# A change to a kernel

A Trainium2 kernel in raw Bass. Each change is traced through the code before it is run; then its result is given, and at the end why.

## The inputs

From the reference program:

~~~python
D_MODEL = 1024
BATCH = 1
SEQ = 512
DEPTH = 1
HEAD_DIM = 64
FOX_HEADS = 8
SB_HEADS = 4
POOL_GROUPS = 4
POOL_WINDOWS = (2, 4, 8, 16)
POOL_GROUP_DIM = 64
FOX_W = FOX_HEADS * HEAD_DIM
SB_W = SB_HEADS * HEAD_DIM
POOL_W = POOL_GROUPS * POOL_GROUP_DIM
D_MIX = FOX_W + POOL_W + SB_W
Q_BLOCK = 128
EPS = 1e-6
NEG = -1e30
IN_SPLITS = (
    FOX_W, FOX_W, FOX_W, FOX_W,
    FOX_HEADS,
    POOL_W, POOL_W,
    SB_W, SB_W, SB_W, SB_W,
)
D_IN = sum(IN_SPLITS)
PLE_DIM = 256
MIX_WIDTH = D_MODEL
ATTN_WIDTH = MIX_WIDTH // 2
CONV_WIDTH = MIX_WIDTH - ATTN_WIDTH
V_DIM = 64
NOPE_DIM = 64
ROPE_DIM = 32
N_ATTN_HEADS = ATTN_WIDTH // V_DIM
Q_RANK = D_MODEL // 4
KV_RANK = D_MODEL // 4
N_CONV_GROUPS = 8
CONV_K = 3
IN_COLS = Q_RANK + KV_RANK + ROPE_DIM + 3 * CONV_WIDTH
D_FF = ((8 * D_MODEL // 3 + 255) // 256) * 256
ROPE_THETA = 10000.0
_drawn_inputs = setup_inputs
def setup_inputs(seed=0):
    out = dict(first_inputs(seed))
    for name, value in second_inputs(seed + 1).items():
        if name != "x":
            out[name + "_2"] = value
    return out
def setup_inputs(seed=0):
    import zlib
    import numpy as np
    out = dict(_drawn_inputs(seed))
    spreads = {}
    factors = {'norm_g': 3.305,
     'q_norm_g': 31.107,
     'k_norm_g': 28.742,
     'pool_scale': 21.964,
     'ple_norm_2': 121.162,
     'mix_pre_norm_2': 8.0,
     'q_norm_2': 8.0,
     'kv_norm_2': 8.0,
     'attn_group_norm_2': 64.0,
     'conv_group_norm_2': 64.0,
     'mix_post_norm_2': 61.913,
     'ffn_pre_norm_2': 45.378,
     'ffn_post_norm_2': 63.124}
    for name, (base, spread) in spreads.items():
        noise = np.random.default_rng([zlib.crc32(name.encode()), seed]).standard_normal(out[name].shape)
        drawn = base * np.exp(spread * noise) if base else spread * noise
        out[name] = __import__('jax').numpy.asarray(drawn.astype(out[name].dtype))
    for name, factor in factors.items():
        out[name] = (out[name] * factor).astype(out[name].dtype)
    return out
~~~

## The kernel

This version passes the check below. Parts that the changes do not touch are left out, as marked.

~~~python
from contextlib import ExitStack
import numpy as np
import concourse.bass as bass
from concourse import mybir
P = 128
F32 = mybir.dt.float32
F32R = mybir.dt.float32r
BF16 = mybir.dt.bfloat16
I32 = mybir.dt.int32
ALU = mybir.AluOpType
ACT = mybir.ActivationFunctionType
AX_X = mybir.AxisListType.X
LOG_EXP = "natural_log_exp_and_others"
S, D = 512, 1024
T = S // P
KD = D // P
HD = 64
# ... lines 18 to 24 left out
FF = 2816
NF = FF // P
# ... lines 27 to 29 left out
WINDOWS = (2, 4, 8, 16)
# ... lines 31 to 38 left out
CHUNKS = (("fq", 4), ("fv", 4), ("fk", 4), ("sf", 3), ("pg", 2), ("px", 2), ("fg", 4), ("sg", 2), ("sq", 2),
          ("sk", 2), ("out1", 8), ("lq", 3), ("lkv", 2), ("conv", 12), ("uq", 2), ("uk", 1), ("uv", 1),
          ("out2c", 4), ("out2a", 4), ("ple", 2), ("ffn", 2 * NF), ("down", NF), ("pgate", 8))
CH, NCH = {}, 0
for _name, _n in CHUNKS:
    CH[_name] = NCH
# ... lines 45 to 55 left out
def psum_tiles():
    tiles = {}
# ... lines 58 to 92 left out
    for k, bank in ((6, 7), (7, 3)):
        tiles["h2", k] = (bank, "dve", None)
    for half in range(2):
        tiles["h2_last", half] = (4 + half, "dve", None)
    group("lq", (0, 1, 2, 3), "act", ("lq", 2))
    group("lkv", (4, 5, 6, 7), "act", ("lkv", 1))
    tiles["R2", 0] = (3, "dve", None)
    n = 0
    for j in range(4):
        for i, name in enumerate(("c", "xv", "b")):
            tiles[name, j] = (n % 8, "dve", CH["conv"] + 3 * j + i)
            n += 1
        for i in range(4 if j == 1 else 0):
            tiles["latT", i] = (n % 8, "act" if i else "dve", None)
            n += 1
        if j == 1:
            tiles["krT", 0] = (n % 8, "act", None)
            n += 1
    for t in range(T):
        for g in range(2):
            tiles["uq", t, g] = ((2 * t + g + 1) % 8, "act", CH["uq"] + 1 if (t, g) == (T - 1, 1) else None)
    for i in range(4):
        tiles["uk", i] = (1 + i, "act", CH["uk"] if i == 3 else None)
    tiles["ssc", 0] = (7, "dve", None)
    group("uv", (5, 6, 0, 3), "act", ("uv", 0))
    for i in range(MLA_H):
        tiles["q2T", i] = ((2, 1, 0, 4, 5, 6, 3, 7)[i], "act", None)
    for g in range(2):
        for t in range(T):
            tiles["out2c", g, t] = (SIDE[t % 2], "act", CH["out2c"] + 2 * g + 1 if t == T - 1 else None)
    for t, g in OUT2_ORDER:
        tiles["out2a", t, g] = (((5, 7), (0, 1), (2, 3), (4, 6))[t][g], "dve",
                                CH["out2a"] + 2 * g + 1 if t == T - 1 else None)
        if (t, g) == (0, 1):
            tiles["ssa", 0] = (2, "dve", None)
    for t in range(T):
        for g in range(2):
            tiles["ple", g, t] = (2 * (t % 2) + g, "act", CH["ple"] + g if t == T - 1 else None)
        if t % 2:
            for j in range(KD // 2):
# ... lines 133 to 147 stand in the diff
    tiles["pgate", 1, T - 1] = (7, "act", None)
    tiles["pgate", 2, T - 1] = (0, "act", CH["pgate"] + 7)
    return tiles
def tile_counts(tiles):
    full, drained, before, out = 0, {"act": 0, "dve": 0, "dve_last": 0}, {}, {}
    for key, (bank, drainer, chunk) in tiles.items():
        if chunk is None:
            full += 1
        drained[drainer] += 1
        own = (drainer, drained[drainer])
        out[key] = (bank, ("tile", full) if chunk is None else ("chunk", chunk + 1), before.get(bank), own)
        before[bank] = own
    return out
def hybrid_kernel(nc, x_d, w_d, cols_d, pos_d, wpool_d, pt_d, gains_d, out_d):
    tiles = tile_counts(psum_tiles())
    with ExitStack() as ctx:
        def sb(name, shape, dt=F32):
            return ctx.enter_context(nc.sbuf_tensor(name, shape, dt))
        def sem(name):
            return ctx.enter_context(nc.semaphore(name))
        x = sb("x", [P, T, D])
        h = sb("h", [P, 2, D])
        aT_hi = sb("aT_hi", [P, KD, S], F32R)
        aT_lo = sb("aT_lo", [P, KD, S], F32R)
        raw = sb("raw", [P, RAW, CW])
        w_hi = sb("w_hi", [P, SLOTS, CW], F32R)
        w_lo = sb("w_lo", [P, SLOTS, CW], F32R)
        g_post = sb("g_post", [P, D])
        g_col = sb("g_col", [P, KD])
        g_col2 = sb("g_col2", [P, KD])
        g_col3 = sb("g_col3", [P, KD])
        R = sb("R", [P, S])
        lat_first = sb("lat_first", [P, 2, S], F32R)
        PT = sb("PT", [P, 2, T, S])
        sp_sum = sb("sp_sum", [P, 2, 3, P])
        arena = sb("arena", [P, 19488])
        ident = sb("ident", [P, P])
        ident_b = sb("ident_b", [P, P], BF16)
        mask_le = sb("mask_le", [P, P], BF16)
# ... lines 187 to 199 left out
        bank = [ctx.enter_context(nc.psum_tensor(f"bank{i}", [P, 512], F32)) for i in range(8)]
# ... lines 201 to 243 left out
        act = ar(0, NF, S)
# ... lines 245 to 261 left out
        hi_made, hi_shared, w_split, w_used = sem("hi_made"), sem("hi_shared"), sem("w_split"), sem("w_used")
        tile_full = sem("tile_full")
        drained = {"act": sem("drained_act"), "dve": sem("drained_dve"), "dve_last": sem("drained_dve_last")}
# ... lines 265 to 267 left out
        act_step, dve_step = sem("act_step"), sem("dve_step")
# ... lines 269 to 279 left out
        mix_hi, mix_lo = sem("mix_hi"), sem("mix_lo")
# ... lines 281 to 289 left out
        def full(eng, key):
            kind, n = tiles[key][1]
            eng.wait_ge(tile_full if kind == "tile" else w_used, n)
        def tbank(key):
            return bank[tiles[key][0]]
        out_tiles = [(g, t, slice(0, S), ("pgate", g, t)) for g in range(2) for t in range(T)][:-1]
        out_tiles += [(1, T - 1, slice(0, S // 2), ("pgate", 1, T - 1)),
                      (1, T - 1, slice(S // 2, S), ("pgate", 2, T - 1))]
# ... lines 298 to 324 left out
        def _(pool):
# ... lines 326 to 356 left out
            def split(c, s, shared, first=False, skipped=0):
                r = s % RAW
                if not shared:
                    pool.wait_ge(raw_in[r], (c - r) * (16 // RAW) + 16)
                    if not first:
                        pool.wait_ge(w_used, c - SLOTS + 1)
                    pool.sem_inc(slot_free, 1)
# ... lines 364 to 388 left out
            splits(SHARED, CH["pgate"], True)
            splits(CH["pgate"], NCH, False, skipped=CH["pgate"] - SHARED)
        @block.tensor
        def _(pe):
            mm = nc.tensor.matmul
            def bank_free(key):
                before = tiles[key][2]
                if before is not None:
                    pe.wait_ge(drained[before[0]], before[1])
# ... lines 398 to 406 left out
            def weights_moving(keys, chunks, width, k0=0, rows=0, ready=None, late=None, before_last=None):
                def step(n, t, parts):
# ... lines 409 to 420 left out
                    if t == T - 1:
                        last.then_inc(w_used, 1)
                    elif n == len(chunks) - 1:
                        last.then_inc(tile_full, 1)
# ... lines 425 to 440 left out
            def weights_still(key, c):
# ... lines 442 to 446 left out
                last.then_inc(w_used, 1)
            def turn(out, in_):
                return nc.tensor.transpose(out, in_, ident[:, :])
            def turn_rows(name, src, ready, base, tiles_of=range(T)):
                for n in range(2 * tiles_of[0], 2 * tiles_of[-1] + 2):
# ... lines 452 to 457 left out
                    last.then_inc(tile_full, 1)
# ... lines 459 to 469 left out
            def turn_columns(j):
                pe.wait_ge(x_in[j], 16)
                for k in (2 * j, 2 * j + 1):
# ... lines 473 to 475 left out
                    last.then_inc(tile_full, 1)
            def fq_step(t, k, last_of=None):
# ... lines 478 to 484 left out
                if k % 2 and t == T - 1:
                    last.then_inc(w_used, 1)
                elif k == KD - 1:
                    last.then_inc(tile_full, 1)
# ... lines 489 to 515 left out
            def turn_heads(name, n, width, src, ready, count):
                pe.wait_ge(ready, count)
                for i in range(n):
# ... lines 519 to 521 left out
                    last.then_inc(tile_full, 1)
# ... lines 523 to 529 left out
            last.then_inc(tile_full, 1)
# ... lines 531 to 539 left out
            last.then_inc(tile_full, 1)
# ... lines 541 to 543 left out
            for i in range(2):
                pe.wait_ge(pooled_made, i + 1)
                bank_free(("y", i))
                mm(tbank(("y", i))[:, :], wpool[:, i, :], pooled[:, i, :], start=True, stop=True).then_inc(tile_full, 1)
# ... lines 548 to 597 left out
            def sqk_piece(m):
# ... lines 599 to 605 left out
                if k == KD - 1:
                    last.then_inc(w_used, 1)
                elif key == ("sk", 1) and k < 6:
                    last.then_inc(sk_read, 1)
            def out1_step(key, t, n, ks, start, end):
# ... lines 611 to 618 left out
                if t == T - 1:
                    last.then_inc(w_used, 1)
                elif end:
                    last.then_inc(tile_full, 1)
# ... lines 623 to 626 left out
            pe.wait_ge(drained["dve"], tiles["sg", 1][3][1])
            pe.wait_ge(drained["act"], tiles["kT", FOX_H // 2 - 1][3][1])
# ... lines 629 to 633 left out
            pe.wait_ge(drained["dve"], tiles["sk", 1][3][1])
# ... lines 635 to 662 left out
            def sb_values(pair):
                heads = (2 * pair, 2 * pair + 1)
                pe.wait_ge(a_made, (heads[1] + 1) * T)
                if pair == 0:
                    pe.wait_ge(drained["dve"], tiles["out1a", 1][3][1])
# ... lines 668 to 702 left out
            def turn_rest(k):
# ... lines 704 to 707 left out
                last.then_inc(tile_full, 1)
# ... lines 709 to 716 left out
            def lq_step(n, t):
# ... lines 718 to 726 left out
                if t == T - 1:
                    last.then_inc(w_used, 1)
                elif n == 2:
                    last.then_inc(tile_full, 1)
            for n in range(3):
# ... lines 732 to 734 left out
                if n == 0:
# ... lines 736 to 738 left out
                    for half in range(2):
# ... lines 740 to 744 left out
                        last.then_inc(tile_full, 1)
# ... lines 746 to 755 left out
            last.then_inc(tile_full, 1)
            def turn_lats():
                pe.wait_ge(lat_scaled, 1)
                for i in range(4):
# ... lines 760 to 763 left out
                    last.then_inc(tile_full, 1)
# ... lines 765 to 768 left out
                last.then_inc(tile_full, 1)
# ... lines 770 to 774 left out
            for k in range(2):
                left_ready(1)
                hi, lo = chunk(CH["uq"] + k)
                for t in range(T):
                    for g in range(2):
# ... lines 780 to 787 left out
                        if (t, g) == (T - 1, 1):
                            last.then_inc(w_used, 1)
                        elif k == 1:
                            last.then_inc(tile_full, 1)
            left_ready(2)
            hi, lo = chunk(CH["uk"])
            for i in range(4):
# ... lines 795 to 799 left out
                last.then_inc(w_used if i == 3 else tile_full, 1)
# ... lines 801 to 805 left out
            last.then_inc(tile_full, 1)
# ... lines 807 to 809 left out
            def out2c_piece(m):
# ... lines 811 to 818 left out
                if t == T - 1 and kk % 2:
                    last.then_inc(w_used, 1)
                elif kk == 3:
                    last.then_inc(tile_full, 1)
            def out2a_block(t, g, k):
# ... lines 824 to 830 left out
                if t == T - 1 and k % 2:
                    last.then_inc(w_used, 1)
                elif k == 3:
                    last.then_inc(tile_full, 1)
# ... lines 835 to 839 left out
            softmax_attention(FOX_H * T, MLA_H, QK2, q2T, k2T, v2, out2c_piece,
                              first=lambda m: pe.wait_ge(drained["act"], tiles["q2T", 2][3][1]),
# ... lines 842 to 855 left out
            last.then_inc(tile_full, 1)
# ... lines 857 to 860 left out
            def turn_pair(p):
                pe.wait_ge(x_new, X_OUT1 + 2 * p + 2)
                for j in range(KD // 2):
# ... lines 864 to 867 left out
                    last.then_inc(tile_full, 1)
            pe.wait_ge(p_split, 2)
            for t in range(T):
                for g in range(2):
# ... lines 872 to 878 left out
                    last.then_inc(w_used if t == T - 1 else tile_full, 1)
                if t == 1:
                    turn_pair(0)
            def ffn_first():
                for half in range(2):
                    cols_of = slice(half * 256, (half + 1) * 256)
                    for b in range(4):
                        hi, lo = chunk(CH["ffn"] + b)
                        if half == 0 and b % 2 == 0:
                            pe.wait_ge(drained["act"], tiles["ple", 1, 2 + b // 2][3][1])
                        if half == 0 and b == 1:
                            turn_pair(1)
                        if half == 1 and b == 1:
# ... lines 892 to 897 left out
                            last.then_inc(tile_full, 1)
# ... lines 899 to 904 left out
                        if half:
                            last.then_inc(w_used, 1)
            def ffn_block(f, c):
                for b in range(4):
# ... lines 909 to 916 left out
                    last.then_inc(w_used, 1)
            def ffn_last(f, c):
                for b in range(2):
# ... lines 920 to 927 left out
                    last.then_inc(w_used, 1)
                pe.wait_ge(w_split, c + 4)
                pe.wait_ge(ffn_act, f)
                for k in range(KD):
                    for b in (2, 3):
                        s = (CH["ffn"] + b) % SLOTS
                        at = slice(k * P, (k + 1) * P)
                        last = three(bank[b][:, :], w_hi[:, s, at], w_lo[:, s, at], aT_hi[:, k, :], aT_lo[:, k, :],
                                     start=(k == 0), stop=(k == KD - 1))
                        if k == KD - 1:
                            last.then_inc(w_used, 1)
                    if k < SLOTS:
                        last.then_inc(left_free, 1)
            ffn_first()
            with pe.Fori(1, NF // 2 - 1) as i:
                ffn_block(i * 2, i * 4 + CH["ffn"])
            ffn_last(NF - 2, CH["down"] - 4)
            def down_step(t, slot, first=False, end=False, last_t=T - 1):
                s = (CH["down"] + slot) % SLOTS
                for g in range(2):
                    at = slice(g * 512, (g + 1) * 512)
                    last = three(bank[2 * t + g][:, :], aT_hi[:, slot, t * P:(t + 1) * P],
                                 aT_lo[:, slot, t * P:(t + 1) * P], w_hi[:, s, at], w_lo[:, s, at], start=first,
                                 stop=end)
                    if t == last_t and g == 1:
                        last.then_inc(w_used, 1)
                    elif end:
                        last.then_inc(tile_full, 1)
            def down_block(k, slot):
                pe.wait_ge(staged, k + 1)
                pe.wait_ge(w_split, k + (CH["down"] + 1))
                for t in range(T):
                    down_step(t, slot)
            pe.wait_ge(staged, 1)
            pe.wait_ge(w_split, CH["down"] + 1)
            for t in (0, 2, 3, 1):
                if t == 1:
                    pe.wait_ge(ffn_act, NF)
                down_step(t, 0, True, last_t=1)
            for k in range(1, 4):
                down_block(k, k)
            rounds = (NF - 4) // 4
# ... lines 970 to 989 stand in the diff
                hi, lo = chunk(CH["pgate"] + 4 * g + n)
                if n == 0 and g < 2 and at.start == 0:
                    bank_free(key)
                elif n == 0:
                    pe.wait_ge(pgate_made, 1)
                for kk, k in enumerate(pairs[n][1]):
                    st = left(k, t)
                    cols_of = slice(kk * S + at.start, kk * S + at.stop)
# ... lines 998 to 1032 stand in the diff
            steps, rsq, order, sq = [0], [0], [0], [0]
            junk = PTf[:, 3072:4096]
            def own(ins):
                steps[0] += 1
                ins.then_inc(act_step, 1)
                act_.wait_ge(act_step, steps[0])
            def drain(key, ins):
                order[0] += 1
                assert tiles[key][3] == ("act", order[0]), key
                ins.then_inc(drained["act"], 1)
            def copy(out, in_, scale=1.0):
                return A(out, in_, ACT.Copy, scale=scale)
            def rsqrt(at):
                rsq[0] += 1
                act_.wait_ge(ms_made, rsq[0])
                own(A(stat[:, 2, at], stat[:, 1, at], ACT.Ln))
                A(stat[:, 2, at], stat[:, 2, at], ACT.Exp, scale=-0.5).then_inc(rs_made, 1)
            def squares(in_, at, scale=1.0):
                if sq[0]:
                    act_.wait_ge(sq_done, sq[0])
                sq[0] += 1
                A(junk[:, 0:in_.shape[-1]], in_, ACT.Square, scale=scale,
                  accum_out=stat[:, 0, at:at + 1]).then_inc(sq_done, 1)
            def split_hi(out, in_, scale=1.0):
                copy(out, in_, scale).then_inc(mix_hi, 1)
            def turned_hi(name, tiles_of=range(T)):
                for n in range(2 * tiles_of[0], 2 * tiles_of[-1] + 2):
                    t, half = n // 2, n % 2
                    full(act_, (name, n))
                    split_hi(aT_hi[:, 4 * half:4 * half + 4, t * P:(t + 1) * P],
                             tbank((name, n))[:, :].rearrange("p (a b) -> p a b", b=P))
            act_.dma_start(g_col[:, :], gains_d[0, 0, :].rearrange("(k p) -> p k", p=P),
                            allow_slow_non_contiguous=True).then_inc(g_col_in, 16)
            act_.dma_start(cols[:, :], cols_d).then_inc(const_in, 16)
            act_.dma_start(wpool[:, :, :], wpool_d).then_inc(const_in, 16)
            act_.dma_start(pos_i[:, :], pos_d).then_inc(const_in, 16)
            nc.scalar.preload_act_table_set(LOG_EXP)
            act_.wait_ge(g_col_in, 16)
            def columns_hi(k):
# ... lines 1072 to 1081 left out
            def qk_rows(name, base):
                for t in range(T):
                    if base and t == 0:
                        act_.wait_ge(tile_full, tiles["qT", FOX_H // 2 - 1][1][1])
# ... lines 1086 to 1094 left out
                    order[0] += 1
                    nc.scalar.sem_inc(drained["act"], 1)
# ... lines 1097 to 1171 left out
            act_.wait_ge(tile_full, tiles["y", 1][1][1])
# ... lines 1173 to 1203 left out
            act_.wait_ge(w_used, CH["sk"] + 2)
# ... lines 1205 to 1240 left out
            for j in range(4):
                if j == 3:
                    act_.wait_ge(w_used, CH["conv"] + 12)
# ... lines 1244 to 1247 left out
                if j == 1:
# ... lines 1249 to 1253 left out
                    act_.wait_ge(drained["act"], order[0])
                    full(act_, ("krT", 0))
                    own(copy(k2T[HD:QK2, 0, :], tbank(("krT", 0))[0:ROPE, :]))
                    order[0] += 1
                    assert tiles["krT", 0][3] == ("act", order[0])
                    nc.scalar.sem_inc(drained["act"], 1)
# ... lines 1260 to 1296 left out
            act_.wait_ge(w_used, CH["out2c"] + 4)
            for k in range(2):
                copy(aT_hi[:, 4 + k, :], pe_raw[:, k, :]).then_inc(p_hi, 1)
            def weights_hi(c, s, used=None):
                act_.wait_ge(raw_in[s % RAW], (c - s % RAW) * (16 // RAW) + 16)
                if used is not None:
                    act_.wait_ge(w_used, used)
# ... lines 1304 to 1342 left out
            next_hi(CH["ffn"] + 2)
            ple_out(3)
            next_hi(CH["ffn"] + 3)
            squares_x(2)
            squares_x(3)
            pair_hi(1)
            rsqrt(slice(12, 16))
            act_.wait_ge(x_new, X_OUT1 + T)
            act_.dma_start(g_post[:, :], gains_d[5, :, :]).then_inc(g_post_in, 16)
            for t in range(T):
                squares(emb[:, t, :], 40 + t)
            rsqrt(slice(40, 44))
            def stage(k, slot, used=None):
                if used is None:
                    act_.wait_ge(left_free, k + 1)
                else:
                    act_.wait_ge(w_used, used)
                copy(aT_hi[:, slot, :].unsqueeze(1), act[:, bass.ds(k, 1), :]).then_inc(stage_hi, 1)
            def ffn_silu(f, slot, c, first, last=False):
                if not (first and slot == 0):
                    weights_hi(c + 3, (CH["ffn"] + 2 * slot + 3) % SLOTS, used=c)
                for k in range(SLOTS if last else 0):
                    stage(k, k)
                act_.wait_ge(w_used, c + 1)
                weights_hi(c + 4, (CH["ffn"] + 2 * slot + 4) % SLOTS)
                act_.wait_ge(ffn_scaled, f + 1)
                A(sg_t[:, slot, :], sg_t[:, slot, :], ACT.Silu).then_inc(ffn_gate, 1)
            for f in range(2):
                ffn_silu(f, f, CH["ffn"] + 2 * f, True)
            with act_.Fori(1, NF // 2 - 1) as i:
                for f in range(2):
                    ffn_silu(i * 2 + f, f, i * 4 + (CH["ffn"] + 2 * f), False)
            act_.wait_ge(emb_made, 1)
            act_.dma_start(g_post[:, :], gains_d[4, :, :]).then_inc(g_post_in, 16)
            for f in range(2):
                ffn_silu(NF - 2 + f, f, CH["down"] - 4 + 2 * f, False, last=(f == 1))
            def down_weights(k, slot):
                c = k + (CH["down"] + 3)
                weights_hi(c, (CH["down"] + 3 + slot) % SLOTS, used=c - 3)
# ... lines 1382 to 1404 stand in the diff
                full(act_, key)
                if n >= 2:
                    act_.wait_ge(out_made, n - 1)
                A(gate_t[:, n % 2, at], tbank(key)[:, 0:at.stop - at.start], ACT.Sigmoid).then_inc(pgate_made, 1)
        @block.vector
        def _(dve):
            V = nc.vector
            steps, rsq, order, lows, sqn, hn, xn = [0], [0], [0], [0], [0], [0], [0]
            def own(ins):
                steps[0] += 1
                ins.then_inc(dve_step, 1)
                dve.wait_ge(dve_step, steps[0])
            def drain(key, ins):
                order[0] += 1
                assert tiles[key][3] == ("dve", order[0]), (key, order[0])
                ins.then_inc(drained["dve"], 1)
            def stt(out, in0, scalar, in1, op0, op1):
                return V.scalar_tensor_tensor(out=out, in0=in0, scalar=scalar, in1=in1, op0=op0, op1=op1)
            def mean_square(at, width, ss=None):
                rsq[0] += 1
                V.tensor_scalar(stat[:, 1, at], stat[:, 0, at] if ss is None else ss, 1.0 / width, EPS, ALU.mult,
                                ALU.add).then_inc(ms_made, 1)
            def newton(c, times=None):
                dve.wait_ge(rs_made, rsq[0])
                y0, ms, r = (stat[:, j, c:c + 1] for j in (2, 1, 3))
                own(V.tensor_scalar(r, y0, y0, ms, ALU.mult, ALU.mult))
                own(V.tensor_scalar(r, r, -0.5, 1.5, ALU.mult, ALU.add))
                if times is None:
                    own(V.tensor_scalar(r, r, y0, None, ALU.mult))
                else:
                    own(V.tensor_scalar(r, r, y0, times, ALU.mult, ALU.mult))
            def rsqrt(at, width, ss=None):
                mean_square(at, width, ss)
                dve.wait_ge(rs_made, rsq[0])
                own(V.tensor_tensor(stat[:, 3, at], stat[:, 2, at], stat[:, 2, at], ALU.mult))
                own(stt(stat[:, 3, at], stat[:, 3, at], -0.5, stat[:, 1, at], ALU.mult, ALU.mult))
                own(stt(stat[:, 3, at], stat[:, 3, at], 1.5, stat[:, 2, at], ALU.add, ALU.mult))
            def split_lo(key, out, in_, hi, scale=None):
                lows[0] += 1
# ... lines 1444 to 1449 left out
                if key is not None:
                    order[0] += 1
                    assert tiles[key][3] == ("dve", order[0]), key
                    dve.wait_ge(mix_lo, lows[0])
                    V.sem_inc(drained["dve"], 1)
            def turned_lo(name, tiles_of=range(T)):
                for n in range(2 * tiles_of[0], 2 * tiles_of[-1] + 2):
                    t, half = n // 2, n % 2
                    at = (slice(None), slice(4 * half, 4 * half + 4), slice(t * P, (t + 1) * P))
                    split_lo((name, n), aT_lo[at], tbank((name, n))[:, :].rearrange("p (a b) -> p a b", b=P),
                             aT_hi[at].bitcast(F32))
# ... lines 1461 to 1467 left out
            V.sem_inc(r_made, 1)
            dve.wait_ge(const_in, 48)
            own(V.tensor_scalar(col("gq"), col("gq"), HD ** -0.5, None, ALU.mult))
            def scaled(key, out):
                full(dve, key)
                drain(key, V.tensor_tensor(out, tbank(key)[:, :], R[:, :], ALU.mult))
                dve.wait_ge(drained["dve"], order[0])
            def gate_rows(name, n, b0):
                for i in range(n):
                    scaled((name, i), gate[:, b0 + i, :])
                    V.sem_inc(gate_scaled, 1)
# ... lines 1479 to 1507 left out
            dve.wait_ge(drained["dve"], order[0])
            qk_norm(T)
            dve.wait_ge(drained["act"], tiles["sf", T - 1][3][1])
# ... lines 1511 to 1522 left out
            dve.wait_ge(drained["dve"], order[0])
            V.tensor_scalar(cum[:, 1, :], cum[:, 0, :], -1.0, None, ALU.mult).then_inc(cum_made, 1)
            for i in range(2):
# ... lines 1526 to 1533 left out
                halves = (WINDOWS[2 * i], WINDOWS[2 * i + 1])
                while w < halves[1]:
                    lo_p = 0 if w < halves[0] else HD
                    at = reach + w
                    own(V.tensor_tensor(dst[lo_p:, at:], src[lo_p:, at:], src[lo_p:, at - w:S + PAD - w], ALU.add))
                    if 2 * w == halves[0]:
# ... lines 1540 to 1619 left out
            def add_out1(key, half, t):
# ... lines 1621 to 1625 left out
                order[0] += 1
                assert tiles[key, t][3] == ("dve", order[0]), key
                V.sem_inc(drained["dve"], 1)
            dve.wait_ge(drained["dve"], order[0])
# ... lines 1630 to 1673 left out
            dve.wait_ge(drained["act"], tiles["lkv", T - 1][3][1])
# ... lines 1675 to 1679 left out
            V.sem_inc(lat_scaled, 1)
# ... lines 1681 to 1690 left out
            V.sem_inc(roped, 1)
            full(dve, ("R2", 0))
            drain(("R2", 0), V.tensor_copy(R[:, :], tbank(("R2", 0))[:, :]))
            dve.wait_ge(drained["dve"], order[0])
            own(V.memset(u[:, :, 0:KERNEL - 1], 0.0))
            for j in range(4):
# ... lines 1697 to 1699 left out
                dve.wait_ge(drained["dve"], order[0])
# ... lines 1701 to 1703 left out
                dve.wait_ge(drained["dve"], order[0])
# ... lines 1705 to 1711 left out
                dve.wait_ge(drained["dve"], order[0])
                V.sem_inc(conv_y, 1)
                if j == 3:
                    dve.wait_ge(w_used, CH["conv"] + 12)
                    for i in range(1, 4):
                        split_lo(None, aT_lo[:, i, :], latT[:, i, :], aT_hi[:, i, :].bitcast(F32),
                                 col("gq2", i) if i < 2 else col("gkv2", i - 2))
                dve.wait_ge(sq_y, j + 1)
                if j > 0:
                    own(V.tensor_tensor(sqs[:, 1, :], sqs[:, 1, :], sq2[:, j % 2, :], ALU.add))
                if j == 1:
                    split_lo(("latT", 0), lat_first[:, 1, :], tbank(("latT", 0))[:, :],
                             lat_first[:, 0, :].bitcast(F32), col("gq2"))
            V.sem_inc(sqs_made, 1)
            for t in range(T):
                dve.wait_ge(drained["act"], tiles["uq", t, 1][3][1])
                qr = q2[:, t, :].rearrange("p (h c) -> p h c", c=QK2)[:, :, HD:]\
                    .rearrange("p h (a b) -> p h a b", b=HALF)
                sn, cn = (cs[:, j, t, :].unsqueeze(1).unsqueeze(1).broadcast_to([P, MLA_H, 2, HALF]) for j in (0, 1))
                by_cos, by_sin = (view(PTf, 2 * j * MLA_H * HALF, MLA_H, 2, HALF) for j in (0, 1))
                own(V.tensor_tensor(by_cos, qr, cn, ALU.mult))
                own(V.tensor_tensor(by_sin, qr, sn, ALU.mult))
                own(V.tensor_tensor(qr[:, :, 0, :], by_cos[:, :, 0, :], by_sin[:, :, 1, :], ALU.subtract))
                own(V.tensor_tensor(qr[:, :, 1, :], by_cos[:, :, 1, :], by_sin[:, :, 0, :], ALU.add))
            V.sem_inc(roped, 1)
            for j in range(4):
                split_lo(None, aT_lo[:, 4 + j, :], y[:, j, :], aT_hi[:, 4 + j, :].bitcast(F32), col("gc", j))
            full(dve, ("ssc", 0))
            drain(("ssc", 0), V.tensor_tensor(stat[:, 0, 60:64], tbank(("ssc", 0))[:, 0:T], stat[:, 2, 4:8],
                                              ALU.mult))
            dve.wait_ge(drained["dve"], order[0])
            rsqrt(slice(60, 64), 512)
            V.tensor_tensor(stat[:, 3, 60:64], stat[:, 3, 60:64], stat[:, 3, 4:8], ALU.mult).then_inc(group_rsqrt, 1)
            def mla_pair(pair):
                out = bank[6][:, :]
                dve.wait_ge(sq_y, 4 + pair + 1)
                split_lo(None, aT_lo[:, pair, :], out, aT_hi[:, pair, :].bitcast(F32), col("ga", pair))
                if pair > 0:
                    own(V.tensor_tensor(sqs[:, 0, :], sqs[:, 0, :], sq2[:, pair % 2, :], ALU.add))
                dve.wait_ge(mix_lo, lows[0])
# ... lines 1752 to 1761 stand in the diff
                t, g = OUT2_ORDER[n]
                key = ("out2a", t, g)
                full(dve, key)
                at = y2[t][:, g * 512:(g + 1) * 512]
                stt(at, tbank(key)[:, :], stat[:, 3, 56 + t:57 + t], at, ALU.mult, ALU.add).then_inc(y2_made, 1)
                dve.wait_ge(y2_made, n + 1)
                order[0] += 1
                assert tiles[key][3] == ("dve", order[0]), key
                V.sem_inc(drained["dve"], 1)
            def pair_lo(p):
                for j in range(KD // 2):
                    dve.wait_ge(mix_hi, lows[0] + 2)
                    for n in range(2):
                        k = 2 * j + n
                        at = (slice(None), k, slice(2 * p * P, 2 * (p + 1) * P))
                        split_lo(("h3", p, j) if n else None, aT_lo[at],
                                 tbank(("h3", p, j))[:, 2 * n * P:2 * (n + 1) * P], aT_hi[at].bitcast(F32),
                                 g_col3[:, k:k + 1])
            def seen_squares(n):
                dve.wait_ge(sq_done, sqn[0] + n)
            dve.wait_ge(g_post_in, 16)
            dve.wait_ge(g_col3_in, 16)
            full(dve, ("out2a", 0, 0))
            full(dve, ("ssa", 0))
            rsqrt(slice(56, 60), 512, ss=tbank(("ssa", 0))[:, 0:T])
            out2_half(0)
            out2_half(1)
            order[0] += 1
            assert tiles["ssa", 0][3] == ("dve", order[0])
            V.sem_inc(drained["dve"], 1)
            for k in range(2):
                dve.wait_ge(p_hi, k + 1)
                V.tensor_tensor(aT_lo[:, 4 + k, :], pe_raw[:, k, :], aT_hi[:, 4 + k, :].bitcast(F32),
                                ALU.subtract).then_inc(p_split, 1)
            seen_squares(1)
            mean_square(slice(8, 9), D)
            out2_half(2)
            newton(8)
            out2_half(3)
            add_post(0, [(0, D, y2[0])], 8)
# ... lines 1802 to 1806 left out
            add_post(1, [(0, D, y2[1])], 9)
# ... lines 1808 to 1812 left out
            add_post(2, [(0, D, y2[2])], 10)
# ... lines 1814 to 1816 left out
            add_post(3, [(0, D, y2[3])], 11)
# ... lines 1818 to 1821 left out
            V.sem_inc(r_made, 1)
            dve.wait_ge(g_post_in, 32)
            sqn[0] += 2 * T + T
            dve.wait_ge(sq_done, sqn[0])
            rsqrt(slice(40, 44), D)
            full(dve, ("R3", 0))
            drain(("R3", 0), V.tensor_copy(R[:, :], tbank(("R3", 0))[:, :]))
            dve.wait_ge(drained["dve"], order[0])
            def emb_row(t):
                own(stt(emb[:, t, :], emb[:, t, :], stat[:, 3, 40 + t:41 + t], g_post[:, :], ALU.mult, ALU.mult))
            def ffn_rows(f, slot, c, first=False):
                dve.wait_ge(w_used, c + 1)
                if not first:
                    dve.wait_ge(ffn_act, f - 1)
                V.tensor_tensor(sg_t[:, slot, :], bank[2 * slot][:, :], R[:, :], ALU.mult).then_inc(ffn_scaled, 1)
                dve.wait_ge(ffn_gate, f + 1)
                dve.wait_ge(w_used, c + 2)
                V.tensor_tensor(act[:, bass.ds(f, 1), :], sg_t[:, slot, :].unsqueeze(1),
                                bank[2 * slot + 1][:, :].unsqueeze(1), ALU.mult).then_inc(ffn_act, 1)
            for f in range(2):
                ffn_rows(f, f, CH["ffn"] + 2 * f, first=True)
                emb_row(2 * f)
                emb_row(2 * f + 1)
            V.sem_inc(emb_made, 1)
            def stage(k, slot):
                dve.wait_ge(stage_hi, k + 1)
                V.tensor_tensor(aT_lo[:, slot, :].unsqueeze(1), act[:, bass.ds(k, 1), :],
                                aT_hi[:, slot, :].bitcast(F32).unsqueeze(1), ALU.subtract).then_inc(staged, 1)
            with dve.Fori(1, NF // 2 - 1) as i:
                for f in range(2):
                    ffn_rows(i * 2 + f, f, i * 4 + (CH["ffn"] + 2 * f))
            ffn_rows(NF - 2, 0, CH["down"] - 4)
            for k in range(4):
                stage(k, k)
            ffn_rows(NF - 1, 1, CH["down"] - 2)
            dve.wait_ge(ffn_act, NF)
            with dve.Fori(1, NF // 4) as i:
                for j in range(4):
                    stage(i * 4 + j, j)
# ... lines 1861 to 1882 stand in the diff
                dve.wait_ge(pgate_made, n + 1)
                s = gate_t[:, n % 2, at]
                own(V.tensor_tensor(s, s, emb[:, t, cols_of], ALU.mult))
                V.tensor_tensor(x[:, t, cols_of], x[:, t, cols_of], s, ALU.add).then_inc(out_made, 1)
def cut_moving(w, ks, at=slice(None)):
    c = np.concatenate([w[k * P:(k + 1) * P, at] for k in ks], axis=1)
    return np.pad(c, ((0, 0), (0, CW - c.shape[1])))
def cut_still(w, at):
    return w[:, at].reshape(KD, P, P).transpose(1, 0, 2).reshape(P, CW)
def lay_out_weights(w_in, w_out, w_in2, w_uq, w_ukv, w_out2, w_gate, w_up, w_down, w_ple, w_pgate):
    c = []
    pairs = [(0, 1), (2, 3), (4, 5), (6, 7)]
    threes = [(0, 1, 2), (3, 4, 5), (6, 7)]
    fq, fk, fv, fg, ff, px, pg, sq, sk, sv, sg = (
        0, 512, 1024, 1536, 2048, 2056, 2312, 2568, 2824, 3080, 3336)
    def moving(w, at, groups):
        c.extend(cut_moving(w, ks, at) for ks in groups)
    def still(w, at, n):
        c.extend(cut_still(w, slice(at + i * P, at + (i + 1) * P)) for i in range(n))
    for at in (fq, fv, fk):
        moving(w_in, slice(at, at + S), pairs)
    moving(np.concatenate([w_in[:, sv:sv + SB_H * HD], w_in[:, ff:ff + FOX_H]], axis=1), slice(None), threes)
    for at, n in ((pg, 2), (px, 2), (fg, 4), (sg, 2), (sq, 2), (sk, 2)):
        still(w_in, at, n)
    for half in (pairs[:3], pairs[3:]):
        for g in range(2):
            moving(w_out, slice(g * 512, (g + 1) * 512), half)
    kr, cb, cc, cx = 2 * RANK, 2 * RANK + ROPE, 2 * RANK + ROPE + 512, 2 * RANK + ROPE + 1024
    moving(np.concatenate([w_in2[:, :RANK], w_in2[:, kr:kr + ROPE]], axis=1), slice(None), threes)
    moving(w_in2, slice(RANK, 2 * RANK), [(0, 1, 2, 3), (4, 5, 6, 7)])
    for j in range(4):
        for at in (cc, cx, cb):
            still(w_in2, at + j * P, 1)
    moving(w_uq, slice(None), [(0,), (1,)])
    by_head = w_ukv.reshape(RANK, MLA_H, 2, HD)
    for part in range(2):
        moving(by_head[:, :, part, :].reshape(RANK, 512), slice(None), [(0, 1)])
    for half in (pairs[2:], pairs[:2]):
        for g in range(2):
# ... lines 1922 to 1924 left out
    for f in range(NF):
        still(w_gate, f * P, 1)
        still(w_up, f * P, 1)
    moving(w_down, slice(None), [(k,) for k in range(NF)])
# ... lines 1929 to 1933 left out
def kernel(**inputs):
# ... lines 1935 to 1940 left out
    halves = np.repeat(np.array(WINDOWS, f32).reshape(2, 2), HD, axis=1)
    rc = 1 / np.minimum(np.arange(1, PAD + 1, dtype=f32)[None, None, :], halves[:, :, None])
    invf = (1.0 / (f32(10000.0) ** (np.arange(HALF, dtype=f32) / f32(HALF)))).astype(f32)
    cols = np.concatenate([
# ... lines 1945 to 1950 left out
        rc.transpose(1, 0, 2).reshape(P, 2 * PAD).astype(f32), (1 / halves).T.astype(f32),
# ... lines 1952 to 1969 left out
~~~

## The check

Each version is built for the chip and then run in the instruction-level simulator with its race detector on. The run must end, and the outputs must be finite and agree with the reference within bounds. A version can fail by a data race, a semaphore race, a deadlock, NaN or inf, wrong values, a read of memory that it has not written, or a refusal by the build. The simulator fills memory that was never written with NaN and refuses most reads of bytes that still belong to an earlier tile. The race detector takes semaphore waits and drains, with what follows from them, as order. Queue order serves between TensorE's matmuls and transposes, except in the row-tile case below; on another engine it does not order a compute instruction's write after an earlier compute instruction's read, whatever the distance. It also counts as data races, when nothing orders them, two engines on one PSUM bank and 32-partition quadrant, reads included; two matmuls from different row tiles of one tiling mode into one bank and quadrant; and two Pool instructions in which different Q7 cores both read or both write the same 16 partitions, the cores being counted from each operand's start partition. A wait on an engine's compute instruction covers its earlier compute instructions. Most reads of SBUF or PSUM bytes last written under another tensor's name are refused, padding included.

## Change 1, to the kernel above

~~~diff
--- before.py
+++ after.py
@@ -133,15 +133,17 @@
                 tiles["h3", t // 2, j] = (4 + j, "dve", None)
     tiles["R3", 0] = (4, "dve", None)
     for t in range(T):
+        if t == T - 1:
+            for n in range(2):
+                tiles["xT", n] = (n, "dve", None)
         for g in range(2):
-            tiles["down", t, g] = (2 * t + g, "dve" if t < T - 1 else "dve_last",
-                                   CH["down"] + NF - 1 if (t, g) == (T - 1, 1) else None)
-        if t == T - 2:
-            for n in range(4):
-                tiles["xT", n] = (n, "dve", None)
-    for n in range(4, 2 * T):
+            tiles["down", t, g] = (2 * t + g, "dve_last", CH["down"] + NF - 1 if (t, g) == (T - 1, 1) else None)
+    for n in range(2, 6):
         tiles["xT", n] = (n, "dve", None)
     for t in range(T):
+        if t == 2:
+            for n in range(6, 2 * T):
+                tiles["xT", n] = (n, "dve", None)
         tiles["pgate", 0, t] = (t, "act", CH["pgate"] + 3 if t == T - 1 else None)
     for t in range(T - 1):
         tiles["pgate", 1, t] = (4 + t, "act", None)
@@ -970,20 +972,18 @@
             with pe.Fori(1, rounds) as i:
                 for j in range(4):
                     down_block(i * 4 + j, j)
-            for k in range(4 * rounds, NF - 4):
+            for k in range(4 * rounds, NF - 3):
                 down_block(k, k % 4)
             def turn_x(tiles_of):
                 turn_rows("xT", lambda t, k: x[:, t, k * P:(k + 1) * P], x_new, X_OUT1 + T, tiles_of)
             for t in range(T):
-                for k in range(NF - 4, NF):
+                if t == T - 1:
+                    turn_x(range(1))
+                for k in range(NF - 3, NF):
                     if t == 0:
                         pe.wait_ge(staged, k + 1)
                         pe.wait_ge(w_split, k + CH["down"] + 1)
-                    if t == T - 1 and k == NF - 2:
-                        turn_x(range(1, 2))
                     down_step(t, k % 4, end=(k == NF - 1))
-                if t == T - 2:
-                    turn_x(range(0, 1))
             x_row = left_row()
             def pgate_step(g, t, n, at=slice(0, S), key=None):
                 key = key or ("pgate", g, t)
@@ -998,35 +998,41 @@
                     last = three(tbank(key)[:, 0:at.stop - at.start], st[0], st[1], hi[:, cols_of], lo[:, cols_of],
                                  start=(k == 0), stop=(k == KD - 1))
                 return last
-            turn_x(range(2, T - 1))
-            for n in range(2):
-                for t in range(T - 1):
-                    if n == 0:
-                        x_row(t)
-                    pgate_step(0, t, n)
-            turn_x(range(T - 1, T))
-            x_row(T - 1)
-            for n in range(2):
-                pgate_step(0, T - 1, n).then_inc(w_used, 1)
-            for n in range(2, 4):
-                for t in range(T):
+            def gate_row(t, ns):
+                for n in ns:
                     last = pgate_step(0, t, n)
                     if t == T - 1:
                         last.then_inc(w_used, 1)
                     elif n == 3:
                         last.then_inc(tile_full, 1)
-            for n in range(3):
-                pgate_step(1, 0, n)
-            pgate_step(1, 0, 3).then_inc(tile_full, 1)
-            for t in range(1, T - 1):
-                for n in range(4):
-                    last = pgate_step(1, t, n)
-                last.then_inc(tile_full, 1)
-            for n in range(4):
-                last = pgate_step(1, T - 1, n, slice(0, S // 2))
-            last.then_inc(tile_full, 1)
-            for n in range(4):
-                pgate_step(1, T - 1, n, slice(S // 2, S), ("pgate", 2, T - 1)).then_inc(w_used, 1)
+            x_row(0)
+            gate_row(0, (0,))
+            turn_x(range(1, 2))
+            gate_row(0, (1, 2))
+            x_row(1)
+            gate_row(1, (0, 1))
+            turn_x(range(2, 3))
+            gate_row(0, (3,))
+            gate_row(1, (2, 3))
+            x_row(2)
+            gate_row(2, (0,))
+            turn_x(range(3, 4))
+            gate_row(2, (1, 2, 3))
+            x_row(T - 1)
+            gate_row(T - 1, range(4))
+            halves = ((slice(0, S // 2), ("pgate", 1, T - 1)), (slice(S // 2, S), ("pgate", 2, T - 1)))
+            for n in range(2):
+                for t in range(T - 1):
+                    pgate_step(1, t, n)
+                pgate_step(1, T - 1, n, *halves[0])
+                pgate_step(1, T - 1, n, *halves[1]).then_inc(w_used, 1)
+            for t in range(T - 1):
+                pgate_step(1, t, 2)
+                pgate_step(1, t, 3).then_inc(tile_full, 1)
+            pgate_step(1, T - 1, 2, *halves[0])
+            pgate_step(1, T - 1, 3, *halves[0]).then_inc(tile_full, 1)
+            for n in (2, 3):
+                pgate_step(1, T - 1, n, *halves[1]).then_inc(w_used, 1)
         @block.scalar
         def _(act_):
             A = nc.scalar.activation
@@ -1382,23 +1388,27 @@
             act_.wait_ge(ffn_act, NF)
             for k in range(4):
                 down_weights(k, k)
+            stage(4, 0, CH["down"] + 1)
             rounds = (NF - 4) // 4
             with act_.Fori(1, rounds) as i:
                 for j in range(4):
-                    stage(i * 4 + j, j, i * 4 + (CH["down"] + j - 3))
+                    stage(i * 4 + (j + 1), (j + 1) % 4, i * 4 + (CH["down"] + j - 2))
                     down_weights(i * 4 + j, j)
             for k in range(4 * rounds, NF - 3):
-                stage(k, k % 4, CH["down"] + k - 3)
+                stage(k + 1, (k + 1) % 4, CH["down"] + k - 2)
+                if k == NF - 4:
+                    stage(k + 2, (k + 2) % 4, CH["down"] + k - 1)
                 down_weights(k, k % 4)
-            for k in range(NF - 3, NF):
-                stage(k, k % 4, CH["down"] + k - 3)
+            stage(NF - 1, (NF - 1) % 4, CH["down"] + NF - 4)
             nc.scalar.preload_act_table_set(LOG_EXP)
             for t in range(T):
-                if t == T - 1:
-                    turned_hi("xT", range(0, 2))
+                if t == T - 2:
+                    turned_hi("xT", range(1))
                 for g in range(2):
                     full(act_, ("down", t, g))
                     squares(tbank(("down", t, g))[:, :], 16 + 2 * t + g, stat[:, 3, 12 + t:13 + t])
+                if t == T - 1:
+                    turned_hi("xT", range(1, 2))
                 rsqrt(slice(24 + t, 25 + t))
             turned_hi("xT", range(2, T))
             for n, (g, t, at, key) in enumerate(out_tiles):
@@ -1752,10 +1762,12 @@
                 V.sem_inc(pv_drained, 1)
             softmax_attention(FOX_H * T, MLA_H, mla_pair)
             V.sem_inc(sqs_made, 1)
-            def add_post(t, halves, at):
+            def add_post(t, halves, at, between=None):
                 for n, (lo_c, hi_c, value) in enumerate(halves):
                     w = post_t[:, t % 2, lo_c:hi_c]
                     own(stt(w, value, stat[:, 3, at:at + 1], g_post[:, lo_c:hi_c], ALU.mult, ALU.mult))
+                if between:
+                    between()
                 xn[0] += 1
                 V.tensor_tensor(x[:, t, :], x[:, t, :], post_t[:, t % 2, :], ALU.add).then_inc(x_new, 1)
             def out2_half(n):
@@ -1861,22 +1873,20 @@
             for k in range(NF // 4 * 4, NF):
                 stage(k, k % 4)
             dve.wait_ge(g_post_in, 48)
+            def down_read(t):
+                for g in range(2):
+                    V.sem_inc(drained["dve_last"], 1)
+                if t > 0:
+                    turned_lo("xT", range(t - 1, t))
             for t in range(T):
-                if t == T - 1:
-                    turned_lo("xT", range(0, 2))
                 sqn[0] += 2
                 dve.wait_ge(sq_done, sqn[0])
                 own(V.tensor_tensor(stat[:, 0, 24 + t:25 + t], stat[:, 0, 16 + 2 * t:17 + 2 * t],
                                     stat[:, 0, 17 + 2 * t:18 + 2 * t], ALU.add))
                 mean_square(slice(24 + t, 25 + t), D)
                 newton(24 + t, stat[:, 3, 12 + t:13 + t])
-                if t == T - 1:
-                    turned_lo("xT", range(2, T - 1))
-                add_post(t, [(g * 512, (g + 1) * 512, tbank(("down", t, g))[:, :]) for g in range(2)], 24 + t)
-                for g in range(2):
-                    if t < T - 1:
-                        order[0] += 1
-                    V.sem_inc(drained[tiles["down", t, g][3][0]], 1)
+                add_post(t, [(g * 512, (g + 1) * 512, tbank(("down", t, g))[:, :]) for g in range(2)], 24 + t,
+                         lambda: down_read(t))
             turned_lo("xT", range(T - 1, T))
             for n, (g, t, at, key) in enumerate(out_tiles):
                 cols_of = slice(g * S + at.start, g * S + at.stop)
~~~

### Trace

1. The hunks in order.
- `psum_tiles`: every `down` tile now drains on `dve_last`. xT0–1 go before down(3,·), xT2–5 after it, and xT6–7 between pgate(0,1) and pgate(0,2). Banks stay n.
- PE down: NF-3 replaces NF-4, and one transpose row goes ahead of down row 3.
- PE gate: `gate_row`, a new interleave, and new `w_used`/`tile_full` placement (banks 0–7).
- ACT: `stage` runs one k earlier; `turned_hi` moves to t=2 and to the end of t=3.
- DVE: `add_post` takes `between`; `down_read` bumps `dve_last`, then runs `turned_lo` for row t-1.

2. Which stages run, and with which waits? NF=22 and rounds=(22-4)//4=4. Slot reuse by k needs chunk down+k-4 used, which is `w_used` ≥ CH+k-3, with CH for CH["down"].
- `stage(4, 0, CH["down"] + 1)` gives CH+1, as needed.
- First trip, i=1, j=0: stage(5,1,CH+2). Middle, i=2, j=3: stage(12,0,CH+9). Last, i=3, j=3: stage(16,0,CH+13). Each equals k-3.
- Tail: k=16 stages 17 at CH+14. k=17 stages 18 at CH+15. k=18 stages 19 at CH+16 and 20 in slot 0 at CH+17. After it comes 21 in slot 1 at CH+18.
Every k from 0 to 21 is staged once and in order, so DVE's `wait_ge(stage_hi, k + 1)` still names the right copy. The `aT_lo` overwrite inherits its order from that wait.

3. Can staging early starve the weights? Stage(20) waits for CH+17, so PE must finish down 16. That block needs chunk CH+16, made by down_weights(13), and stage 16, issued at k=15; both come earlier on ACT. Then down_weights(18) makes chunk CH+21 after `w_used` CH+18, reached with down 17, whose chunk (weights 14) and stage (k=16) are also earlier. No cycle.

4. PE down. Fori i=1..3 covers k=4..15 and `range(4 * rounds, NF - 3)` covers 16, 17, 18. The tail holds 19, 20, 21 in slots 3, 0, 1, with `staged` and `w_split` waited for at t=0. Row 3, g=1 bumps `w_used` once per k: 4+12+3+3=22 chunks. down(3,1) waits for CH+22, which matches.

5. Do `tile_full` counts follow the dictionary? PE emits down(0..2,·), xT0, xT1, down(3,0). Then `turn_x(range(1, 2))` gives xT2–3, `turn_x(range(2, 3))` gives xT4–5, `gate_row(0, (3,))` gives pgate(0,0), and `gate_row(1, (2, 3))` gives pgate(0,1). Next are xT6–7, pgate(0,2), pgate(1,0..2) and pgate(1,3). The dictionary gives the same sequence. down(3,1), pgate(0,3) and pgate(2,3) are chunk tiles and take no count.

6. Drain counts. `down_read` adds 2 to `dve_last` per row, so down(t,g) is 2t+g+1, as `tile_counts` assigns. On `dve`, R3 is followed by xT0..7, and DVE drains rows 0, 1, 2 in `down_read(1..3)` and row 3 after the loop. The assertion in `split_lo` holds. The bare `sem_inc` is no completion signal by itself, as the Trainium skill's PSUM page says of sequencer instructions; here both bank reads are in `own(stt(...))`, which waits on `dve_step` before it.

7. Is there a circular wait? DVE in `down_read(1)` needs ACT's split of row 0, placed before squares(2). ACT needs xT0 full. PE sends it after down row 2, needing x_new for row 0 (add_post(0) is finished) and `dve_last` 1 and 2, already given. ACT's earlier rsqrt(25) needs the `mean_square` of t=1, which DVE issued before the products. Closed for row 0.

8. Row 1: `down_read(2)` needs ACT's `turned_hi("xT", range(1, 2))`, after squares(3) and before rsqrt(27). Squares(3) needs only down row 3. xT2 needs PE past `x_row(0)` and `gate_row(0, (0,))`; row 0's low half was made in `down_read(1)`, x_new of row 1 followed it, and banks 2, 3 were released as `dve_last` 3, 4. DVE then finishes add_post(2) and issues mean_square(27), releasing ACT. Had rsqrt(27) stood before the transpose split this would have cycled; it stands after.

9. Row 2: `down_read(3)` needs ACT's final `turned_hi`. PE reaches xT4 after `x_row(1)` and the gate parts; row 1 was drained in `down_read(2)`, x_new of row 2 is given, banks 4, 5 have counts 5, 6. Row 3's transpose needs counts 7, 8 and add_post(3), which waits only for row 2's split. Its wait behind `x_row(2)` is met by that same split. No cycle.

10. Does ACT overwrite staged operands? xT0 goes into `aT_hi[:, 0:4, 0:P]`, the columns of down row 0. Its full count follows down row 2, hence all row 0 reads; the tensor page says matmuls complete in program order. Down row 3 reads columns 384:512 only. Rows 1–3 of xT follow all down work. The low half waits for `mix_hi`, inheriting this order.

11. Banks. While bank 0 accumulates pgate(0,0), transposes write 2, 3; bank 1 is open during 4, 5; bank 2 during 6, 7. bank_free for pgate(0,0..3) names xT0..3, all drained before use. pgate(1,0..3) names xT4..7. ACT squares, then DVE products, then PE transposes are chained by `sq_done` and `dve_last`, so no two engines share a bank.

12. The second gate half. At n=0 `halves[1]` has at.start=256, so `pe.wait_ge(pgate_made, 1)` protects bank 0 from ACT's first sigmoid, whose tile pgate(0,0) was already signalled. `w_used` rises after n=0, n=1, then twice at the very end: pgate+8 in all, as pgate(2,3) expects. Chunks 4..7 need at least pgate+1..+4, given by `gate_row(T - 1, range(4))`. Each bank sees n=0,1,2,3, so one start clears it.

13. `post_t` is reused at t+2 after the x add of t. Later `own` waits on DVE, such as those of t+1, cover that read. The product is awaited before `between` runs, and `lambda: down_read(t)` runs inside its own iteration. Final x updates wait for `pgate_made`, after PE read x.

14. The bodies of `left_row` and `turn_rows` are not printed; the printed calls keep rows 0..3 in order, and `left_row()` is still created after at least one transpose. The lines of `split_lo` with its `mix_hi` wait are left out too; hi and lo orders agree.

15. No fault is found. The riskiest access is ACT writing xT0 into `aT_hi` while PE still has down row 3 to do, together with DVE blocking inside `down_read`. The first is closed by `full(act_, (name, n))` and disjoint columns, the second by `turned_hi("xT", range(1, 2))` standing before rsqrt of row 3. The forecast is a pass.

Verdict before the run: it passes the check (chance of passing: 89 in 100).

### Result

The version passed the check. It also gave the right result on a Trainium2 chip.

## Why change 1 passed

A near version failed with a data race:

~~~text
PsumBankConflict: PSUM bank conflict (core 0): Activation READ(bank6) and the earlier DVE READ(bank6) both use PSUM bank 6, partitions 0-31, and nothing orders them: the earlier instruction is DVE instruction #637 and engine Activation is only synchronized with DVE instructions through #633.
[cut]
~~~

From that version to this one:

~~~diff
--- before.py
+++ after.py
@@ -139,7 +139,10 @@
         for g in range(2):
             tiles["down", t, g] = (2 * t + g, "dve_last", CH["down"] + NF - 1 if (t, g) == (T - 1, 1) else None)
-    for n in range(2, 2 * T):
+    for n in range(2, 6):
         tiles["xT", n] = (n, "dve", None)
     for t in range(T):
+        if t == 2:
+            for n in range(6, 2 * T):
+                tiles["xT", n] = (n, "dve", None)
         tiles["pgate", 0, t] = (t, "act", CH["pgate"] + 3 if t == T - 1 else None)
     for t in range(T - 1):
~~~

The easiest place to break it is the numbering of `tile_full`. `tile_counts` gives each non-chunk tile its target from the dictionary order, while TensorE increments in issue order: pgate(0,0) at `gate_row(0, (3,))`, pgate(0,1) at `gate_row(1, (2, 3))`, then xT6 and xT7 at `turn_x(range(3, 4))`. Call the count after xT5 F. The lines `if t == 2:` / `for n in range(6, 2 * T):` give pgate(0,0) F+1, pgate(0,1) F+2, xT6 F+3 and xT7 F+4, as TensorE counts.

The near version listed xT6 and xT7 before the pgate tiles, so xT6 got F+1, which the completion of pgate(0,0) already satisfies. ACT's `turned_hi` could then read bank 6 before the transpose. The earlier DVE read is likely the `stt` over down(3,0), also bank 6, in `add_post` of row 3; the message does not name the lines. With the right target, ACT waits for the transpose, which `bank_free` holds behind `dve_last`, incremented only after the awaited `stt` reads. The rule is from the code and the message: a count stands for a tile only if both orders agree. The PSUM page adds that ACT and DVE reads of one bank and quadrant collide.

The trace in hindsight. The forecast was right. Step 5 decided it: it compares the TensorE increments with the dictionary, including xT6 and xT7 between pgate(0,1) and pgate(0,2). Step 11 adds the release of banks before transposes. One detail of step 4 is false: for k=0 the call `down_step(t, 0, True, last_t=1)` makes row 1, not row 3, bump `w_used`; there is still one bump per k, so the total of 22 stands. Step 15 named the early write of xT0 and the wait inside `down_read` as riskiest; the near version's failure lay in the order that step 5 had closed. Steps 7 to 9 rest on the left-out body of `turn_rows` for its waits, and step 14 leaves open `left_row` and part of `split_lo`. The pass settles those doubts for the simulator, and the chip run gave a right result as well.

To carry over. When tiles are reordered under a counting semaphore whose targets come from a table, list the producer's increments in issue order and match each to its table entry, interleaved tiles above all. A target that is too low lets a reader into a PSUM bank that another engine is still reading.
